# Extending the seven-product scheme to the last feed-forward groups: new weight slots, parking the residual in DRAM, and moved Vector steps

A Trainium2 kernel in raw Bass, reviewed for correctness before it was run.

## The reference

~~~python
import math
import jax, jax.numpy as jnp
from jax import lax
import numpy as np
D_MODEL = 2048
BATCH = 1
SEQ = 256
DEPTH = 1
SB_HEADS = 4
SB_HEAD_DIM = 256
SB_WIDTH = SB_HEADS * SB_HEAD_DIM
Q_BLOCK = 128
K_BLOCK = 128
GM_GROUPS = 4
GM_CHUNK = 128
GM_WIDTH = 512
GM_GROUP_DIM = GM_WIDTH // GM_GROUPS
S5_WIDTH = 512
S5_GROUP_DIM = 16
S5_GROUPS = S5_WIDTH // S5_GROUP_DIM
S5_STATE = 64
S5_DT_MIN = 1e-3
S5_DT_MAX = 1e-1
N_BRANCH = 3
MEM_LEN = 256
X_HEADS = 4
X_HEAD_DIM = 128
X_WIDTH = X_HEADS * X_HEAD_DIM
FFN_HIDDEN = ((8 * D_MODEL + 3 * 256 - 1) // (3 * 256)) * 256
RMS_EPS = 1e-6
OFF_Q = SB_WIDTH
OFF_K = OFF_Q + SB_WIDTH
OFF_V = OFF_K + SB_WIDTH
OFF_GM = OFF_V + 2 * GM_WIDTH
OFF_S5 = OFF_GM + S5_WIDTH
N_IN = OFF_S5 + N_BRANCH * D_MODEL
kernel_name = "hybrid_sb_gmlp_s5_gated_block"
def rms_norm(x, gain):
    xf = x.astype(jnp.float32)
    y = xf * lax.rsqrt(jnp.mean(xf * xf, axis=-1, keepdims=True) + RMS_EPS)
    return (y * gain.astype(jnp.float32)).astype(x.dtype)
def stick_breaking_attention(q, k, v):
    b, h, s, dh = q.shape
    nb = s // Q_BLOCK
    scale = dh ** -0.5
    kb_idx = jnp.arange(K_BLOCK)
    u_strict = (kb_idx[:, None] > kb_idx[None, :]).astype(jnp.float32)
    outs = []
    for i in range(nb):
        klen = (i + 1) * Q_BLOCK
        nkb = klen // K_BLOCK
        qi = q[:, :, i * Q_BLOCK:(i + 1) * Q_BLOCK]
        ki = k[:, :, :klen]
        vi = v[:, :, :klen]
        z = jnp.einsum('bhqd,bhkd->bhqk', qi, ki, preferred_element_type=jnp.float32) * scale
        qpos = i * Q_BLOCK + jnp.arange(Q_BLOCK)
        mask = jnp.arange(klen)[None, :] < qpos[:, None]
        ls_neg = jax.nn.log_sigmoid(-z)
        log_1m = jnp.where(mask, ls_neg, 0.0).reshape(b, h, Q_BLOCK, nkb, K_BLOCK)
        local = jnp.einsum('bhqcj,js->bhqcs', log_1m, u_strict)
        blk = jnp.sum(log_1m, axis=-1)
        c_idx = jnp.arange(nkb)
        m_strict = (c_idx[:, None] > c_idx[None, :]).astype(jnp.float32)
        carry = jnp.einsum('bhqc,cd->bhqd', blk, m_strict)
        log_w = (z + ls_neg).reshape(b, h, Q_BLOCK, nkb, K_BLOCK) + local + carry[..., None]
        w = jnp.where(mask, jnp.exp(log_w.reshape(b, h, Q_BLOCK, klen)), 0.0)
        o = jnp.einsum('bhqk,bhkd->bhqd', w.astype(v.dtype), vi, preferred_element_type=jnp.float32)
        outs.append(o.astype(v.dtype))
    return jnp.concatenate(outs, axis=2)
def spatial_gating(uv, v_gain, w_s, b_s):
    u, v = jnp.split(uv, 2, axis=-1)
    v = rms_norm(v, v_gain)
    b, s, _ = v.shape
    vc = v.reshape(b, s // GM_CHUNK, GM_CHUNK, GM_GROUPS, GM_GROUP_DIM)
    causal = jnp.tril(jnp.ones((GM_CHUNK, GM_CHUNK), dtype=bool))
    w = jnp.where(causal[None], w_s, 0.0).astype(v.dtype)
    mixed = jnp.einsum('gts,bcsgd->bctgd', w, vc) + b_s.T.astype(v.dtype)[None, None, :, :, None]
    return u * mixed.reshape(b, s, GM_WIDTH)
def _ssm_combine(left, right):
    a1r, a1i, b1r, b1i = left
    a2r, a2i, b2r, b2i = right
    return (a2r * a1r - a2i * a1i,
            a2r * a1i + a2i * a1r,
            a2r * b1r - a2i * b1i + b2r,
            a2r * b1i + a2i * b1r + b2i)
def s5_layer(u, lam_re, lam_im, log_dt, b_re, b_im, c_re, c_im, d_skip, w_glu):
    bsz, s, _ = u.shape
    f32 = jnp.float32
    ug = u.reshape(bsz, s, S5_GROUPS, S5_GROUP_DIM).astype(f32)
    lr, li = lam_re.astype(f32), lam_im.astype(f32)
    dt = jnp.exp(log_dt.astype(f32))[:, None]
    mag = jnp.exp(lr * dt)
    a_re, a_im = mag * jnp.cos(li * dt), mag * jnp.sin(li * dt)
    den = lr * lr + li * li
    x_ = a_re - 1.0
    f_re = (x_ * lr + a_im * li) / den
    f_im = (a_im * lr - x_ * li) / den
    br, bi = b_re.astype(f32), b_im.astype(f32)
    bb_re = f_re[..., None] * br - f_im[..., None] * bi
    bb_im = f_re[..., None] * bi + f_im[..., None] * br
    bu_re = jnp.einsum('bsgc,gnc->bsgn', ug, bb_re)
    bu_im = jnp.einsum('bsgc,gnc->bsgn', ug, bb_im)
    shp = (1, s, S5_GROUPS, S5_STATE)
    ar = jnp.broadcast_to(a_re[None, None], shp)
    ai = jnp.broadcast_to(a_im[None, None], shp)
    _, _, x_re, x_im = lax.associative_scan(_ssm_combine, (ar, ai, bu_re, bu_im), axis=1)
    y = (jnp.einsum('bsgn,gcn->bsgc', x_re, c_re.astype(f32))
         - jnp.einsum('bsgn,gcn->bsgc', x_im, c_im.astype(f32))
         + d_skip.astype(f32).reshape(S5_GROUPS, S5_GROUP_DIM) * ug)
    y = jax.nn.gelu(y.reshape(bsz, s, S5_WIDTH)).astype(u.dtype)
    a, g = jnp.split(y @ w_glu, 2, axis=-1)
    return a * jax.nn.sigmoid(g)
def memory_cross_attention(h, mem_n, w_q, w_kv, w_o):
    b, s, _ = h.shape
    q = (h @ w_q).reshape(b, s, X_HEADS, X_HEAD_DIM)
    k, v = jnp.split(mem_n @ w_kv, 2, axis=-1)
    k = k.reshape(b, MEM_LEN, X_HEADS, X_HEAD_DIM)
    v = v.reshape(b, MEM_LEN, X_HEADS, X_HEAD_DIM)
    z = jnp.einsum('bshd,bmhd->bhsm', q, k, preferred_element_type=jnp.float32) * (X_HEAD_DIM ** -0.5)
    p = jax.nn.softmax(z, axis=-1).astype(v.dtype)
    o = jnp.einsum('bhsm,bmhd->bshd', p, v)
    return o.reshape(b, s, X_WIDTH) @ w_o
def setup_inputs(seed: int = 0) -> dict:
    key = jax.random.key(seed)
    ks = jax.random.split(key, 32)
    L, D = DEPTH, D_MODEL
    def nrm(k, shape, fan_in):
        return jax.random.normal(k, shape, jnp.float32) * (fan_in ** -0.5)
    def gain(k, shape):
        return 1.0 + 0.02 * jax.random.normal(k, shape, jnp.float32)
    n_idx = jnp.arange(S5_STATE, dtype=jnp.float32)
    return {
        "x": jax.random.normal(ks[0], (BATCH, SEQ, D), jnp.float32),
        "mem": jax.random.normal(ks[1], (BATCH, MEM_LEN, D), jnp.float32),
        "mix_pre_gain": gain(ks[2], (L, D)),
        "mix_post_gain": gain(ks[3], (L, D)),
        "w_in": nrm(ks[4], (L, D, N_IN), D),
        "gm_v_gain": gain(ks[5], (L, GM_WIDTH)),
        "gm_w_s": nrm(ks[6], (L, GM_GROUPS, GM_CHUNK, GM_CHUNK), GM_CHUNK),
        "gm_b_s": gain(ks[7], (L, GM_GROUPS, GM_CHUNK)),
        "s5_lam_re": -0.5 + 0.01 * jax.random.normal(ks[8], (L, S5_GROUPS, S5_STATE), jnp.float32),
        "s5_lam_im": jnp.pi * n_idx + 0.01 * jax.random.normal(ks[9], (L, S5_GROUPS, S5_STATE), jnp.float32),
        "s5_log_dt": jax.random.uniform(ks[10], (L, S5_GROUPS), jnp.float32,
                                        minval=math.log(S5_DT_MIN), maxval=math.log(S5_DT_MAX)),
        "s5_b_re": nrm(ks[11], (L, S5_GROUPS, S5_STATE, S5_GROUP_DIM), 2 * S5_GROUP_DIM),
        "s5_b_im": nrm(ks[12], (L, S5_GROUPS, S5_STATE, S5_GROUP_DIM), 2 * S5_GROUP_DIM),
        "s5_c_re": nrm(ks[13], (L, S5_GROUPS, S5_GROUP_DIM, S5_STATE), 2 * S5_STATE),
        "s5_c_im": nrm(ks[14], (L, S5_GROUPS, S5_GROUP_DIM, S5_STATE), 2 * S5_STATE),
        "s5_d": jax.random.normal(ks[15], (L, S5_WIDTH), jnp.float32),
        "s5_w_glu": nrm(ks[16], (L, S5_WIDTH, 2 * S5_WIDTH), S5_WIDTH),
        "w_br_a": nrm(ks[17], (L, SB_WIDTH, D), SB_WIDTH),
        "w_br_b": nrm(ks[18], (L, GM_WIDTH, D), GM_WIDTH),
        "w_br_c": nrm(ks[19], (L, S5_WIDTH, D), S5_WIDTH),
        "w_out": nrm(ks[20], (L, D, D), D),
        "xattn_pre_gain": gain(ks[21], (L, D)),
        "xattn_post_gain": gain(ks[22], (L, D)),
        "mem_gain": gain(ks[23], (L, D)),
        "w_xq": nrm(ks[24], (L, D, X_WIDTH), D),
        "w_xkv": nrm(ks[25], (L, D, 2 * X_WIDTH), D),
        "w_xo": nrm(ks[26], (L, X_WIDTH, D), X_WIDTH),
        "ffn_pre_gain": gain(ks[27], (L, D)),
        "ffn_post_gain": gain(ks[28], (L, D)),
        "w_ffn_in": nrm(ks[29], (L, D, 2 * FFN_HIDDEN), D),
        "w_ffn_out": nrm(ks[30], (L, FFN_HIDDEN, D), FFN_HIDDEN),
    }
def reference(x, mem, mix_pre_gain, mix_post_gain, w_in, gm_v_gain, gm_w_s, gm_b_s,
              s5_lam_re, s5_lam_im, s5_log_dt, s5_b_re, s5_b_im, s5_c_re, s5_c_im, s5_d,
              s5_w_glu, w_br_a, w_br_b, w_br_c, w_out, xattn_pre_gain, xattn_post_gain,
              mem_gain, w_xq, w_xkv, w_xo, ffn_pre_gain, ffn_post_gain, w_ffn_in, w_ffn_out):
    b, s, d = x.shape
    for l in range(DEPTH):
        h = rms_norm(x, mix_pre_gain[l])
        proj = h @ w_in[l]
        q, k, v, gm_uv, s5_u, gates = jnp.split(proj, [OFF_Q, OFF_K, OFF_V, OFF_GM, OFF_S5], axis=-1)
        to_heads = lambda t: t.reshape(b, s, SB_HEADS, SB_HEAD_DIM).transpose(0, 2, 1, 3)
        y_a = stick_breaking_attention(to_heads(q), to_heads(k), to_heads(v))
        y_a = y_a.transpose(0, 2, 1, 3).reshape(b, s, SB_WIDTH) @ w_br_a[l]
        y_b = spatial_gating(jax.nn.gelu(gm_uv), gm_v_gain[l], gm_w_s[l], gm_b_s[l]) @ w_br_b[l]
        y_c = s5_layer(s5_u, s5_lam_re[l], s5_lam_im[l], s5_log_dt[l], s5_b_re[l], s5_b_im[l],
                       s5_c_re[l], s5_c_im[l], s5_d[l], s5_w_glu[l]) @ w_br_c[l]
        g = jax.nn.sigmoid(gates).reshape(b, s, N_BRANCH, d)
        merged = g[:, :, 0] * y_a + g[:, :, 1] * y_b + g[:, :, 2] * y_c
        x = x + rms_norm(merged @ w_out[l], mix_post_gain[l])
        h = rms_norm(x, xattn_pre_gain[l])
        m = rms_norm(mem, mem_gain[l])
        x = x + rms_norm(memory_cross_attention(h, m, w_xq[l], w_xkv[l], w_xo[l]), xattn_post_gain[l])
        h = rms_norm(x, ffn_pre_gain[l])
        gt, up = jnp.split(h @ w_ffn_in[l], 2, axis=-1)
        x = x + rms_norm((jax.nn.silu(gt) * up) @ w_ffn_out[l], ffn_post_gain[l])
    return x
_drawn_inputs = setup_inputs
def setup_inputs(seed=0):
    import zlib
    import numpy as np
    out = dict(_drawn_inputs(seed))
    spreads = {}
    factors = {'mix_pre_gain': 2.837,
     'mix_post_gain': 3.756,
     'gm_v_gain': 8.0,
     'gm_b_s': 6.261,
     's5_lam_re': 64.0,
     's5_lam_im': 33.648,
     's5_log_dt': 34.648,
     's5_b_re': 46.504,
     's5_b_im': 46.784,
     's5_c_re': 46.2,
     's5_c_im': 47.792,
     'xattn_pre_gain': 4.467,
     'xattn_post_gain': 13.451,
     'mem_gain': 3.202,
     'ffn_pre_gain': 11.316,
     'ffn_post_gain': 21.761}
    for name, (base, spread) in spreads.items():
        noise = np.random.default_rng([zlib.crc32(name.encode()), seed]).standard_normal(out[name].shape)
        drawn = base * np.exp(spread * noise) if base else spread * noise
        out[name] = __import__('jax').numpy.asarray(drawn.astype(out[name].dtype))
    for name, factor in factors.items():
        out[name] = (out[name] * factor).astype(out[name].dtype)
    return out
~~~

## The kernel before

This version passed the check below.

Parts that the change does not touch are left out, as marked.

~~~python
from contextlib import ExitStack
import math
import concourse.bass as bass
from concourse import mybir
F32 = mybir.dt.float32
F32R = mybir.dt.float32r
BF16 = mybir.dt.bfloat16
ACT = mybir.ActivationFunctionType
ALU = mybir.AluOpType
AX = mybir.AxisListType
P = 128
HALVES = 2
SEQ = P * HALVES
D = 2048
NC = 512
KT = D // P
UK = 2
RING = 4
CU = KT // UK
HEADS, HDIM = 4, 256
GROUPS, GCHUNK = 4, 128
S5_PAIRS, S5_TILES = 16, 4
STATE, GCH = 64, 16
XHEADS, XDIM = 4, 128
FFN = 5632
OFF_GATES = 3072 + 1024 + 512
OFF_S5 = 3072 + 1024
EPS = 1e-6
U_S5, U_PRE, U_PROJ, U_MID, U_GLU, U_GATE = 0, 8, 32, 96, 104, 108
U_BR, U_OUT, U_MK, U_XQ, U_MV = 172, 204, 236, 244, 252
U_XO, U_FI, U_FO, U_END = 260, 268, 444, 532
G_S5, G_PRE, G_PROJ, G_MID, G_GLU, G_GATE, G_BR, G_OUT, G_MK, G_XQ, G_MV, G_XO, G_FI, G_FO = (
    0, 1, 4, 12, 13, 15, 23, 35, 39, 40, 41, 42, 46, 47)
T_GLU, T_BR, T_X1 = 0, 2, 10
S_FI = U_FI + 12
B11, B12, B22, B21 = range(4)
PAIRS = (0, 0, 2, 2, 2, 2, 2, 2, 2, 1, 1)
EARLY_SLOTS, GROUP_SLOTS = 4, 2 if max(PAIRS) > 1 else 0
OUT_SLOTS = 3
SLOTS = RING + EARLY_SLOTS + GROUP_SLOTS + OUT_SLOTS
OUT_GROUPS = ((0, 1, 2), (0, 1, 2, 3))
SUMS = (0, 1, 2, 3)
SUMS_OF = ((1, 2), (3,))
LEAD = 2
class Body:
    def __init__(self, i, first, order):
        self.i, self.p, self.first, self.order = i, PAIRS[i] if i < 11 else 0, first, order
        self.end = first + len(order)
        self.last = {kind: first + n for n, (kind, _) in enumerate(order)}
        if i > 10:
            return
        self.gates_end = first + sum(kind != "up" for kind, _ in order[:order.index(("up", 2 * PAIRS[i - 1] if i > 1 else 4))])
def segment(i):
    n0 = 2 * PAIRS[i - 1]
# ... lines 55 to 57 left out
def out_segment(m):
    groups = range(len(OUT_GROUPS[m]), 11)
    plain = [(f"n{n}", UK * g + k) for g in groups[:-2] for n in range(2) for k in range(UK)]
    plain += [(f"n{n}", UK * groups[-2] + k) for n in range(2) for k in range(2 * UK)]
    products = [(kind, g) for g in OUT_GROUPS[m] for kind in ("P1", "P2", "P5", "P7", "P6", "P3", "P4")]
    return spread(plain, products, len(plain) - 4 - 4 * m, 6 - 2 * m)
def spread(plain, products, n, lead):
    order, done = [], 0
    for k, product in enumerate(products):
        upto = lead + (k + 1) * (n - lead) // (len(products) + 1)
        order += plain[done:upto] + [product]
        done = upto
    return order + plain[done:]
def late_units():
    steps, bodies, wanted = [], [], []
    def now():
        return S_FI + len(steps)
    for i in range(1, 14):
        order = segment(i) if i < 12 else out_segment(i - 12)
        if i != 11:
            bodies.append(Body(i, now(), order))
        else:
            s_fo = now() + len(order)
        at = {what: now() + n for n, what in enumerate(order)}
        for kind, g in order:
            if kind in ("gate", "up"):
                steps.append([(kind, i - 1, g), 0, []])
                continue
            if kind in ("n0", "n1"):
                steps.append([("out", 2 * (i - 12) + int(kind[1]), g), 0, []])
                continue
            b11, b12, b22, b21 = [("block", i, g, n) for n in range(4)]
            v = now()
            steps.append([{"P2": b21, "P3": b22, "P7": b12}.get(kind, b11), 0, []])
            if kind == "P5":
                wanted.append((max(at["P1", g] + 1, v - 2), b11, b12, b11, at["P1", g] + 1, v))
            if kind == "P6":
                wanted.append((max(at["P5", g] + 1, v - 2), b11, b22, b11, at["P5", g] + 1, v))
            if kind == "P7":
                wanted.append((max(at["P5", g] + 1, v - 2), b12, b22, b12, 0, v))
            if kind == "P4":
                wanted.append((max(at["P6", g] + 1, v - 2), b11, b21, b11, at["P6", g] + 1, v))
    for number, (v, dst, minuend, subtrahend, splits, product) in enumerate(sorted(wanted, key=lambda w: w[0]), 1):
        steps[v - S_FI][2].append((dst, minuend, subtrahend, splits, number))
        steps[product - S_FI][1] = number
    first, last = {}, {}
    for n, (key, _, sums) in enumerate(steps):
        for k in [key] + [k for t in sums for k in t[:3]]:
            first.setdefault(k, S_FI + n)
            last[k] = S_FI + n
    outs = bodies[10:]
    half = outs[1].last["P4"]
    free = [S_FI - RING + 1 + k for k in range(RING)] + [0] * (SLOTS - RING - OUT_SLOTS) + [s_fo + 1] * OUT_SLOTS
    rounds = [S_FI // RING] * RING + [0] * (SLOTS - RING)
    loads, place = [], {}
    for key in sorted(first, key=lambda k: first[k]):
        slots = list(range(RING))
        if last[key] < bodies[9].end:
            slots += range(RING, RING + EARLY_SLOTS)
        if bodies[1].first + 2 * RING <= first[key] and last[key] < bodies[7].end:
            slots += range(RING + EARLY_SLOTS, SLOTS - OUT_SLOTS)
        if first[key] >= s_fo + 8 and last[key] < half:
            slots += range(SLOTS - OUT_SLOTS + (last[key] >= outs[0].last["P1"]), SLOTS)
        slot = min(slots, key=lambda k: free[k])
        assert free[slot] <= first[key]
        rounds[slot] += 1
        place[key] = slot, rounds[slot] * 16
        loads.append((key, slot, free[slot]))
        free[slot] = last[key] + 1
    plan = {}
    for n, (key, t, sums) in enumerate(steps):
        plan[S_FI + n] = place[key] + (t, [tuple(place[k] for k in a[:3]) + a[3:] for a in sums])
    return loads, plan, bodies[:10], outs, half, s_fo, now()
LATE_LOADS, LATE_STEPS, BODIES, OUTS, HALF, S_FO, S_END = late_units()
COUNT = [sum(p > 0 for p in PAIRS[:i + 1]) for i in range(11)]
N_X, N_GM, N_Y1, N_MEM, N_X1, N_Y2, N_X2, N_Y3 = range(8)
C_MIX, C_XAT, C_MEM, C_FFN, C_LRE, C_LIM, C_LDT, C_D, C_BS, C_END = 0, 16, 32, 48, 64, 80, 96, 112, 116, 120
OUT_PARTS = ((0, 0, 1024), (0, 1024, 2048), (1, 0, 512), (1, 512, 1024), (1, 1024, 1536), (1, 1536, 2048))
TWO_PI = 2 * math.pi
PI_A = 6.28125
PI_B = 0.0019350051879882812
PI_C = TWO_PI - PI_A - PI_B
ROUND = 1.5 * 2 ** 23
PI_MAX = 3.1415925
# ... lines 142 to 154 left out
def trunk(nc, units, x, x_t, mem, mem_t, columns, gm_ws_t, s5_b_t, s5_c_t, gm_v_gain,
          mix_post_gain, xattn_post_gain, ffn_post_gain, out):
    with ExitStack() as ctx:
        base = (nc.sbuf_base + 31) // 32 * 32
        KB = 1024
        def at(name, kb, shape, dt=F32):
            return nc.alloc_sbuf_tensor_at(name, [P] + shape, dt, offset=base + int(kb * KB))
        def ps(name, shape):
            return ctx.enter_context(nc.psum_tensor(name, shape, F32))
        def sem(name):
            return ctx.enter_context(nc.semaphore(name))
        raw = at("raw", 0, [RING, UK, NC])
        late_raw = [raw[:, k] for k in range(RING)] + [at(f"raw{kb}", kb, [UK, NC])[:] for kb in (112, 116, 156, 160) + ((104, 148) if GROUP_SLOTS else ()) + (56, 64, 68)]
        w_hi = at("w_hi", 16, [RING, UK, NC], F32R)
        w_lo = at("w_lo", 32, [RING, UK, NC], F32R)
        xT_hi = at("xT_hi", 48, [KT, SEQ], F32R)
        xT_lo = at("xT_lo", 64, [KT, SEQ], F32R)
        x_raw = at("x_raw", 80, [KT, SEQ])
        x_tok = at("x_tok", 96, [HALVES, D])
        proj = at("proj", 80, [32, HALVES, P])
        yaT_hi = at("yaT_hi", 80, [8, SEQ], F32R)
        yaT_lo = at("yaT_lo", 88, [8, SEQ], F32R)
        ycT_hi = at("ycT_hi", 96, [4, SEQ], F32R)
        ycT_lo = at("ycT_lo", 100, [4, SEQ], F32R)
        gT_hi = at("gT_hi", 112, [4, SEQ], F32R)
# ... lines 180 to 243 left out
        pT = at("pT", 168, [XHEADS, 2, SEQ])
        oT_hi = at("oT_hi", 176, [XHEADS, SEQ], F32R)
        oT_lo = at("oT_lo", 196, [XHEADS, SEQ], F32R)
        xsm = at("xsm", 200, [4, XHEADS * HALVES])
        hT_hi = at("hT_hi", 80, [FFN // P, SEQ], F32R)
        hT_lo = at("hT_lo", 124, [FFN // P, SEQ], F32R)
        silu_g = at("silu_g", 168, [HALVES, NC])
        hb = at("hb", 172, [HALVES, NC])
        hT_st = at("hT_st", 176, [HALVES, 4, 4, 32])
        h_blk = at("h_blk", 196, [HALVES, 4, 4, 32])
        xg = at("xg", 140, [HALVES, 4, 4, P])
        S_f = at("S_f", 176, [4, 2, P])
        S_hi = [at(f"S_hi{g}", kb, [4, 2, P], F32R) for g, kb in enumerate((120, 108))]
        S_lo = [at(f"S_lo{g}", kb, [4, 2, P], F32R) for g, kb in enumerate((164, 152))]
        e_sb = at("e_sb", 200, [NC])
        h_f = [at(f"h_f{k}", kb, [4, SEQ]) for k, kb in enumerate((164, 48, 48, 60, 60)[:len(SUMS)])]
        H_f = [at(f"H_f{k}", kb, [4, 2, P]) for k, kb in enumerate((120, 52, 52, 52, 52)[:len(SUMS)])]
        H_hi = [at(f"H_hi{k}", kb, [4, 2, P], F32R) for k, kb in enumerate((72, 168, 176))]
        H_lo = [at(f"H_lo{k}", kb, [4, 2, P], F32R) for k, kb in enumerate((76, 172, 196))]
        H_hi, H_lo = H_hi + H_hi[:1], H_lo + H_lo[:1]
        yg3 = at("yg3", 48, [HALVES, D])
        post_gain3 = at("post_gain3", 64, [D])
        junk = at("junk", 202.5, [NC])
        ident = at("ident", 204.5, [P])
        lt = at("lt", 205, [P])
        gt = at("gt", 205.5, [P])
# ... lines 270 to 275 left out
        halfpi = at("halfpi", 207.75, [1])
        scrap = at("scrap", 207.78125, [4])
        warm = at("warm", 164, [NC], BF16)
        acc = ps("acc", [P, HALVES, NC])
        side = ps("side", [P, 4, NC])
        tr = ps("tr", [P, 2, NC])
        def bank(b, h):
            return acc[:, h] if b == 0 else tr[:, h] if b == 3 else side[:, 2 * (b - 1) + h]
        def gate_bank(i, h):
            return acc[:, h] if i % 2 == 0 else tr[:, h]
        def up_bank(i, h):
            return side[:, h] if i % 2 == 0 else side[:, 2 + h]
        w_landed = [sem(f"w_landed{i}") for i in range(SLOTS)]
        hi_ready, lo_ready, unit_used = sem("hi_ready"), sem("lo_ready"), sem("unit_used")
        acc0_full = sem("acc0_full")
        acc_taken = [sem("acc0_taken"), sem("acc1_taken")]
        turned, turn_hi, turn_lo = sem("turned"), sem("turn_hi"), sem("turn_lo")
        inv_ready, rstd_ready = sem("inv_ready"), sem("rstd_ready")
        act_own, dve_own, pool_own = sem("act_own"), sem("dve_own"), sem("pool_own")
        xT_landed = [sem(f"xT_landed{i}") for i in range(CU)]
        x_landed = [sem(f"x_landed{i}") for i in range(4)]
        xT_hi_ready, xT_lo_ready, mT_hi_ready, mT_lo_ready = (
            sem("xT_hi_ready"), sem("xT_lo_ready"), sem("mT_hi_ready"), sem("mT_lo_ready"))
        x_squared = sem("x_squared")
        const_ready, warm_ready, cols_landed = sem("const_ready"), sem("warm_ready"), sem("cols_landed")
# ... lines 301 to 325 left out
            sem("t_ready"), sem("p1_copied"), sem("u_part"), sem("u_done"), sem("silu_ready"), sem("up_taken"))
        u2_seeded, p5_copied, up0_seeded, gate1_seeded, up1_seeded = (
            sem("u2_seeded"), sem("p5_copied"), sem("up0_seeded"), sem("gate1_seeded"), sem("up1_seeded"))
        hs_ready, hs_hi, hs_lo = sem("hs_ready"), sem("hs_hi"), sem("hs_lo")
        hT_turned, hT_hi_ready, hT_ready = sem("hT_turned"), sem("hT_hi_ready"), sem("hT_ready")
        y2_part, y2_std, x2_turned, x2_hi, x2_lo = (
            sem("y2_part"), sem("y2_std"), sem("x2_turned"), sem("x2_hi"), sem("x2_lo"))
        squared, x1_ready, x2_ready = sem("squared"), sem("x1_ready"), sem("x2_ready")
        k_turned, kx_ready, q_turned, qx_ready = sem("k_turned"), sem("kx_ready"), sem("q_turned"), sem("qx_ready")
        xz_done, xmax_ready, xexp_done, xp_ready, p_turned, pT_ready, xo_done, xo_hi, xo_lo = (
            sem("xz_done"), sem("xmax_ready"), sem("xexp_done"), sem("xp_ready"), sem("p_turned"),
            sem("pT_ready"), sem("xo_done"), sem("xo_hi"), sem("xo_lo"))
        last_seeded, y3_part, y3_std, out_ready, out_landed = sem("last_seeded"), sem("y3_part"), sem("y3_std"), sem("out_ready"), sem("out_landed")
        block = ctx.enter_context(nc.Block())
        x_v = x[0].rearrange("(h p) d -> p h d", p=P)
        mem_v = mem[0].rearrange("(h p) d -> p h d", p=P)
        out_v = out[0].rearrange("(h p) d -> p h d", p=P)
        @block.sync
        def _(sp_):
            def load(u, slot):
                if not isinstance(u, int) or u >= RING:
                    sp_.wait_ge(lo_ready, u - (RING - 1))
                src = units[u] if isinstance(u, int) else units[bass.ds(u, 1)].rearrange("o p n -> (o p) n")
                sp_.dma_start(raw[:, slot].rearrange("p a b -> p (a b)"), src).then_inc(w_landed[slot], 16)
            def load_x_turned(j):
                sp_.dma_start(x_raw[:, UK * j:UK * (j + 1)].rearrange("p k t -> p (k t)"), x_t[j]).then_inc(xT_landed[j], 16)
            def load_x(n):
                sp_.dma_start(x_tok[:, :, n * NC:(n + 1) * NC], x_v[:, :, n * NC:(n + 1) * NC]).then_inc(x_landed[n], 16)
            sp_.dma_start(raw[:, 0, 0], units[0][:, 0:NC]).then_inc(wa_landed[0], 16)
            sp_.dma_start(x_raw[:, 1], x_t[0][:, SEQ:]).then_inc(xT_landed[0], 16)
            sp_.dma_start(raw[:, 0, 1], units[0][:, NC:]).then_inc(w_landed[0], 16)
            sp_.dma_start(x_raw[:, 2], x_t[1][:, 0:SEQ]).then_inc(xa_landed[1], 16)
            sp_.dma_start(raw[:, 1, 0], units[1][:, 0:NC]).then_inc(wa_landed[1], 16)
            sp_.dma_start(x_raw[:, 3], x_t[1][:, SEQ:]).then_inc(xT_landed[1], 16)
            sp_.dma_start(raw[:, 1, 1], units[1][:, NC:]).then_inc(w_landed[1], 16)
            for j in range(2, RING):
                load_x_turned(j)
# ... lines 363 to 372 left out
            for n, (key, slot, splits) in enumerate(LATE_LOADS):
                if splits:
                    sp_.wait_ge(lo_ready, splits)
                elif slot < RING + EARLY_SLOTS:
                    sp_.wait_ge(x2_ready, 8)
                elif slot < SLOTS - OUT_SLOTS:
                    sp_.wait_ge(s_lo, 2)
                if splits == S_FO + 1:
                    sp_.wait_ge(unit_used, S_FO)
                sp_.dma_start(late_raw[slot].rearrange("p a b -> p (a b)"), units[S_FI + n]).then_inc(w_landed[slot], 16)
            for k, (h, c0, c1) in enumerate(OUT_PARTS):
                sp_.wait_ge(out_ready, k + 1)
                sp_.dma_start(out_v[:, h, c0:c1], xres[:, h, c0:c1]).then_inc(out_landed, 16)
            sp_.wait_ge(out_landed, 16 * len(OUT_PARTS))
        @block.gpsimd
        def _(pool):
# ... lines 389 to 403 left out
            g.memset(sinT[:, :, 0:1], 0.0).then_inc(table_seeded, 1)
            pool.wait_ge(x_landed[3], 16)
            g.dma_start(B_all[:], s5_b_t).then_inc(b_landed, 16)
            g.dma_start(C_all[:], s5_c_t).then_inc(c_landed, 16)
# ... lines 408 to 410 left out
            for h in range(HALVES):
                pool.wait_ge(acc_taken[h], G_S5 + 1)
            pool.wait_ge(b_landed, 16)
            stage_s5(0)
            with pool.Fori(1, S5_TILES) as i:
                pool.wait_ge(s5_turned, i)
                pool.wait_ge(s5_bu, i)
                stage_s5(i)
            def stage_qk(i):
# ... lines 420 to 430 left out
            for h in range(HALVES):
                pool.wait_ge(acc_taken[h], G_MID)
            pool.wait_ge(gT_ready, 4)
            stage_qk(0)
            stage_v(0)
            load_ws(0)
            pool.wait_ge(qk_blocked, 1)
            spread_qk(qk_blk0)
            stage_qk(1)
            for i in range(1, HEADS):
                pool.wait_ge(qk_blocked, i + 1)
                pool.wait_ge(z_done, i)
                spread_qk(qk_blk)
                if i + 1 < HEADS:
                    stage_qk(i + 1)
                pool.wait_ge(ya_done, i)
                stage_v(i)
                pool.wait_ge(wsT_ready, i)
                load_ws(i)
            pool.wait_ge(yb_lo, 4)
            pool.wait_ge(ya_lo, 4)
            g.dma_start(xres[:], x_v).then_inc(xres_landed, 16)
            pool.wait_ge(mg_ready, 4)
            g.dma_start(m_raw[:], mem_t).then_inc(m_raw_landed, 16)
            g.dma_start(mq[:], mem_v).then_inc(mq_landed, 16)
            g.dma_start(post_gain[:], mix_post_gain[0:1].to_broadcast([P, D])).then_inc(gain_landed, 16)
            for h in range(HALVES):
                pool.wait_ge(acc_taken[h], G_OUT + 4)
            g.dma_start(post_gain[:], xattn_post_gain[0:1].to_broadcast([P, D])).then_inc(gain_landed, 16)
            def spread_blocks(i):
                pool.wait_ge(h_blocked, i)
                if i > 1:
                    pool.wait_ge(hT_ready, i - 1)
                for a in range(4):
                    for b in range(4):
                        g.dma_start(hT_st[32 * a:32 * a + 32, :, b].rearrange("p h k c -> p h (k c)"),
                                    h_blk[32 * b:32 * b + 32, :, a].rearrange("p h k c -> p h (k c)")).then_inc(hT_turned, 16)
            spread_blocks(1)
            for i in range(2, 12):
                spread_blocks(i)
            pool.wait_ge(unit_used, S_FO)
            pool.wait_ge(lo_ready, HALF)
            g.dma_start(post_gain3[:], ffn_post_gain[0:1].to_broadcast([P, D])).then_inc(gain_landed, 16)
        @block.scalar
        def _(act):
            own = Chain(act, act_own)
            a_ = nc.scalar
            def r_of(n, h):
                return rstd[:, n, h:h + 1]
            def split(ub, qb, j):
                u = ub + j
                if isinstance(u, int) and u >= U_END:
                    return
                act.wait_ge(w_landed[j % RING], (qb + j // RING + 1) * 16)
                if not isinstance(u, int) or u >= RING:
                    act.wait_ge(unit_used, u - (RING - 1))
                a_.activation(w_hi[:, j % RING], raw[:, j % RING], ACT.Copy).then_inc(hi_ready, 1)
            def split_first(j, need, dst=w_hi):
                act.wait_ge(w_landed[j % RING], (U_FI // RING + j // RING + 1) * 16)
                act.wait_ge(unit_used, need)
                a_.activation(dst[:, j % RING], raw[:, j % RING], ACT.Copy).then_inc(hi_ready, 1)
            def split_late(v):
                if v >= S_END:
# ... lines 494 to 497 left out
                else:
                    act.wait_ge(w_landed[slot], landed)
                act.wait_ge(unit_used, v - (RING - 1))
                a_.activation(w_hi[:, v % RING], late_raw[slot], ACT.Copy).then_inc(hi_ready, 1)
            def wait_acc(h, g, u_last):
                if h == 0:
# ... lines 504 to 558 left out
            for j in range(2):
                act.wait_ge(xa_landed[j], 16)
                a_.activation(xT_hi[:, 2 * j], x_raw[:, 2 * j], ACT.Copy, scale=cols[:, C_MIX + 2 * j:C_MIX + 2 * j + 1]).then_inc(first_hi, 1)
                act.wait_ge(wa_landed[j], 16)
                a_.activation(w_hi[:, j, 0], raw[:, j, 0], ACT.Copy).then_inc(first_hi, 1)
                act.wait_ge(xT_landed[j], 16)
                a_.activation(xT_hi[:, 2 * j + 1], x_raw[:, 2 * j + 1], ACT.Copy,
                              scale=cols[:, C_MIX + 2 * j + 1:C_MIX + 2 * j + 2]).then_inc(xT_hi_ready, 1)
                act.wait_ge(w_landed[j], 16)
                a_.activation(w_hi[:, j, 1], raw[:, j, 1], ACT.Copy).then_inc(hi_ready, 1)
            for j in range(2, RING):
                x_hi(j)
# ... lines 571 to 583 left out
            act.dma_start(vgain[:], gm_v_gain[0:1].to_broadcast([P, NC])).then_inc(vgain_landed, 16)
            def gate_chunks(ub, qb, g, slot, n, step, accs=(0, 3)):
                for j in range(CU * n):
                    step(j)
# ... lines 588 to 768 left out
            for j in range(4, 8):
                act.wait_ge(w_landed[j % RING], (q_xo + 2) * 16)
                act.wait_ge(unit_used, U_XO)
                a_.activation(w_hi2[:, j % RING], raw[:, j % RING], ACT.Copy).then_inc(hi_ready, 1)
            split_first(0, U_XO + 1)
            for h in range(HALVES):
# ... lines 775 to 800 left out
            split_first(10, U_FI + 3)
            act.wait_ge(x2_ready, 8)
            for n in range(2):
                square_quarter(N_X2, n, 26 + 2 * n)
            split_first(11, U_FI + 4)
            for n in range(2, 4):
                square_quarter(N_X2, n, 26 + 2 * n)
            root(N_X2, 5)
            act.wait_ge(rstd_ready, 6)
            def gate_half(i):
                for h in range(HALVES):
                    wait_acc(h, i * 2 + G_FI, i * 16 + (U_FI + 7))
                    a_.activation(silu_g[:, h], acc[:, h], ACT.Silu, scale=r_of(N_X2, h)).then_inc(acc_taken[h], 1)
            def s_hi_part(g):
                act.wait_ge(s_ready, g + 1)
                if g == 1:
                    act.wait_ge(unit_used, U_FI + 8)
                a_.activation(S_hi[g][:].rearrange("p m q t -> p (m q t)"), S_f[:].rearrange("p m q t -> p (m q t)"),
                              ACT.Copy).then_inc(s_hi, 1)
            gate_half(0)
            for v in range(S_FI - RING, S_FI):
                split_late(v + RING)
            def gate_silu(i):
                act.wait_ge(unit_used, BODIES[i].gates_end if i < 10 else BODIES[9].end + CU - 2 * PAIRS[10])
                act.wait_ge(up_taken, 2 * i)
                for h in range(HALVES):
                    a_.activation(silu_g[:, h], gate_bank(i, h), ACT.Silu, scale=r_of(N_X2, h)).then_inc(silu_ready, 1)
            for b in BODIES:
                i = b.i
# ... lines 830 to 877 left out
            for m, b in enumerate(OUTS):
                sums_at = {b.first + b.order.index(("P5", SUMS[k])) - 5: k for k in SUMS_OF[m]}
                for v in range(b.first, b.end):
# ... lines 881 to 902 left out
                    split_late(v + RING)
            act.wait_ge(y3_part, 1)
            for h in range(HALVES):
                y3_square(3, h, bank(1, h))
                a_.activation(rstd[:, N_Y3, h:h + 1], ss[:, N_Y3 % 4, h, 3:4], ACT.Sqrt, scale=1.0 / D,
                              bias=inv[:, N_Y3, h:h + 1]).then_inc(y3_std, 1)
        @block.vector
        def _(dve):
            own = Chain(dve, dve_own)
            v_ = nc.vector
            def split(ub, j):
# ... lines 914 to 917 left out
                dve.wait_ge(hi_ready, u + 1)
                v_.tensor_tensor(w_lo[:, s], raw[:, s], w_hi[:, s].bitcast(F32), ALU.subtract).then_inc(lo_ready, 1)
            def split_at(slot, v, hi=w_hi, lo=w_lo):
                dve.wait_ge(hi_ready, v + 1)
                v_.tensor_tensor(lo[:, v % RING], late_raw[slot], hi[:, v % RING].bitcast(F32), ALU.subtract).then_inc(lo_ready, 1)
            def split_first(j, hi=w_hi, lo=w_lo):
                split_at(j % RING, U_FI + j, hi, lo)
            def split_late(v):
# ... lines 926 to 928 left out
                for (dst, _), (minuend, m_landed), (subtrahend, s_landed), splits, number in sums:
                    dve.wait_ge(w_landed[minuend], m_landed)
                    dve.wait_ge(w_landed[subtrahend], s_landed)
                    if splits:
                        dve.wait_ge(lo_ready, splits)
                    if number > 1:
                        dve.wait_ge(t_ready, number - 1)
                    v_.tensor_tensor(late_raw[dst], late_raw[minuend], late_raw[subtrahend], ALU.subtract).then_inc(t_ready, 1)
                split_at(slot, v)
            def wait_acc(h, g, u_last):
# ... lines 939 to 1001 left out
            for j in range(2):
# ... lines 1003 to 1006 left out
                dve.wait_ge(first_hi, 2 * j + 2)
                v_.tensor_tensor(w_lo[:, j, 0], raw[:, j, 0], w_hi[:, j, 0].bitcast(F32), ALU.subtract).then_inc(first_lo, 1)
                dve.wait_ge(xT_hi_ready, j + 1)
                v_.scalar_tensor_tensor(xT_lo[:, 2 * j + 1], x_raw[:, 2 * j + 1], cols[:, C_MIX + 2 * j + 1:C_MIX + 2 * j + 2],
                                        xT_hi[:, 2 * j + 1].bitcast(F32), ALU.mult, ALU.subtract).then_inc(xT_lo_ready, 1)
                dve.wait_ge(hi_ready, j + 1)
                v_.tensor_tensor(w_lo[:, j, 1], raw[:, j, 1], w_hi[:, j, 1].bitcast(F32), ALU.subtract).then_inc(lo_ready, 1)
            for j in range(2, RING):
                dve.wait_ge(xT_landed[j], 16)
# ... lines 1016 to 1026 left out
            def s5_angles(step):
# ... lines 1028 to 1035 left out
                else:
                    reduce_angle(ang[:], sinA[:])
                    own.link(v_.tensor_scalar(ang[:], ang[:], PI_MAX, -PI_MAX, ALU.min, ALU.max))
                    v_.scalar_tensor_tensor(cosA[:], ang[:], -1.0, ang[:], ALU.mult, ALU.max).then_inc(prm_ang, 1)
            def s5_magnitude(step):
                if step == 0:
# ... lines 1042 to 1055 left out
            def table_level(k, parts):
                L = 1 << k
# ... lines 1058 to 1302 left out
            for j in range(CU):
                if j == 0:
                    dve.wait_ge(rstd_ready, 3)
                    dve.wait_ge(xres_landed, 16)
                if 1 <= j < 5:
                    residual(j - 1, yg, N_Y1, x1_ready, G_MK)
# ... lines 1309 to 1323 left out
            MX, NB, SUM, INV = range(4)
# ... lines 1325 to 1359 left out
            def x2_update(h, n):
                dve.wait_ge(acc_taken[h], G_XO + n + 1)
                q = slice(n * NC, (n + 1) * NC)
                v_.scalar_tensor_tensor(xres[:, h, q], yg[:, h, q], rstd[:, N_Y2, h:h + 1], xres[:, h, q],
                                        ALU.mult, ALU.add).then_inc(x2_ready, 1)
            def x2_scale(h, n):
                dve.wait_ge(x2_turned, 4 * h + n + 1)
# ... lines 1367 to 1426 left out
            def x_sums_lo(g):
                dve.wait_ge(s_hi, g + 1)
                v_.tensor_tensor(S_lo[g][:].rearrange("p m q t -> p (m q t)"), S_f[:].rearrange("p m q t -> p (m q t)"),
                                 S_hi[g][:].rearrange("p m q t -> p (m q t)").bitcast(F32), ALU.subtract).then_inc(s_lo, 1)
            def hidden_product(i):
                if i == 0:
# ... lines 1433 to 1435 left out
                else:
                    dve.wait_ge(silu_ready, 2 * i)
                    dve.wait_ge(h_blocked, i)
                dve.wait_ge(unit_used, BODIES[i].end if i < 10 else S_FO)
                for h in range(HALVES):
                    v_.scalar_tensor_tensor(hb[:, h], up_bank(i, h), rstd[:, N_X2, h:h + 1], silu_g[:, h],
# ... lines 1442 to 1453 left out
            for v in range(S_FI - RING, S_FI):
                split_late(v + RING)
            for b in BODIES:
                i = b.i
                for v in range(b.first, b.end):
                    if i == 1 and v == b.first:
                        x_sums(0)
                    if i == 1 and v == b.first + 2:
                        x_sums_lo(0)
                    if i == 1 and v == b.first + 3:
                        dve.wait_ge(s_lo, 1)
                        x_sums(1)
                    if i > 1 and v == b.first:
                        hidden_product(i - 2)
                    if i > 2 and v == b.first + 3:
                        hidden_lo(i - 2)
                    if i == 2 and v == b.first + 1:
                        x_sums_lo(1)
                    if i > 1 and v == b.first + 6:
                        hidden_turn(i - 1)
                    if b.p and v == b.last["P6"]:
                        dve.wait_ge(unit_used, v + 1)
                        dve.wait_ge(p5_copied, COUNT[i])
                        v_.tensor_tensor(up_bank(i, 0), up_bank(i, 1), e_sb[:], ALU.add).then_inc(up0_seeded, 1)
                    if b.p and v == b.last["P7"] + 1:
                        dve.wait_ge(gate1_seeded, COUNT[i])
                        v_.tensor_tensor(up_bank(i, 1), up_bank(i, 1), e_sb[:], ALU.add).then_inc(up1_seeded, 1)
                    split_late(v + RING)
            def hidden_sums(k):
                own.link(v_.tensor_tensor(h_f[k][:].rearrange("p k t -> p (k t)"),
                                          hT_hi[:, 4 * SUMS[k]:4 * SUMS[k] + 4].rearrange("p k t -> p (k t)").bitcast(F32),
# ... lines 1485 to 1513 left out
            for m, b in enumerate(OUTS):
# ... lines 1515 to 1517 left out
                for v in range(b.first, b.end):
# ... lines 1519 to 1548 left out
                        y3_sum(1)
                    if m == 1 and v == b.last["P4"] + 2:
                        dve.wait_ge(u_done, 2)
                        dve.wait_ge(unit_used, b.last["P4"] + 1)
                        for h in range(HALVES):
                            v_.tensor_tensor(bank(1, h), bank(1, h), y3_part_of(3, h), ALU.add).then_inc(last_seeded, 1)
                    if m == 1 and v in (b.end - 4, b.end - 3):
                        y3_gained(v - b.end + 4)
                    split_late(v + RING)
            y3_gained(2)
            own.link(v_.tensor_reduce(inv[:, N_Y3], ss[:, N_Y3 % 4, :, 0:3], AX.X, ALU.add))
            v_.tensor_scalar(inv[:, N_Y3], inv[:, N_Y3], 1.0 / D, EPS, ALU.mult, ALU.add).then_inc(y3_part, 1)
            for h in range(HALVES):
                dve.wait_ge(squared, 41 + h)
                own.link(v_.tensor_tensor(yg3[:, h, 3 * NC:], bank(1, h), post_gain3[:, 3 * NC:], ALU.mult))
                dve.wait_ge(y3_std, h + 1)
                own.link(v_.reciprocal(rstd[:, N_Y3, h:h + 1], rstd[:, N_Y3, h:h + 1]))
                for half, c0, c1 in OUT_PARTS:
                    if half == h:
                        v_.scalar_tensor_tensor(xres[:, h, c0:c1], yg3[:, h, c0:c1], rstd[:, N_Y3, h:h + 1],
                                                xres[:, h, c0:c1], ALU.mult, ALU.add).then_inc(out_ready, 1)
        @block.tensor
        def _(pe):
            def chunk(ub, j0, g, units, hi, lo, side_step=None, first=True, last=True, k0=0, b=0, lag=1):
                for j in range(units):
# ... lines 1574 to 1770 left out
            def x2_turn(h, n):
                pe.wait_ge(x2_ready, 4 * h + n + 1)
                if 2 <= 4 * h + n < 4:
                    pe.wait_ge(x2_scaled, 4 * h + n - 1)
# ... lines 1775 to 1779 left out
                tt.then_inc(x2_turned, 1)
            def half_unit(b, h, hi, lo, kt0, whi, wlo, begin, end, between=None):
                tok = slice(h * P, (h + 1) * P)
                for k in range(UK):
# ... lines 1784 to 1888 left out
            for m, b in enumerate(OUTS):
                seen = set()
                for v, (kind, g) in enumerate(b.order[:-4] if m else b.order, b.first):
                    begin = kind not in seen
                    seen.add(kind)
                    if kind == "n0":
                        if begin and m == 0:
                            pe.wait_ge(silu_ready, 20)
                        if begin and m == 1:
                            for h in range(HALVES):
                                pe.wait_ge(acc_taken[h], G_FO + 1)
                        pe.wait_ge(hT_ready, max(g // 2 + 1, 9))
                        late_unit(v, [bank(0, h) for h in range(HALVES)], g, begin, hT_hi, hT_lo)
                    if kind == "n1":
                        if begin and m == 0:
                            pe.wait_ge(up_taken, 22)
                        if begin and m == 1:
                            for h in range(HALVES):
                                pe.wait_ge(acc_taken[h], G_FO + 2)
                        pe.wait_ge(hT_ready, max(g // 2 + 1, 9))
                        late_unit(v, [bank(1, h) for h in range(HALVES)], g, begin, hT_hi, hT_lo)
                    if kind == "P1":
# ... lines 1911 to 1924 left out
                    if kind == "P4":
                        late_product(v, acc[:, 1], *h_block(g, 1, 1), False)
            pe.wait_ge(last_seeded, 2)
            for h in range(HALVES):
                tok = slice(h * P, (h + 1) * P)
# ... lines 1930 to 1941 left out
def kernel(**inputs):
# ... lines 1943 to 2009 left out
    for name, a in laid.items():
        a = _np.ascontiguousarray(a)
        arrays[f"in_{name}"] = a
        args.append(nc.dram_tensor(f"in_{name}", a.shape, _mybir.dt.from_np(a.dtype), kind="ExternalInput").ap())
    args.append(nc.dram_tensor("out_0", (1, SEQ, D), F32, kind="ExternalOutput").ap())
# ... lines 2015 to 2018 left out
~~~

## The change

The change runs two seven-product pairs in every feed-forward group from 2 to 10, where the last two groups had only one. To free SBUF, the residual `xres` is stored to the output tensor once `x2_ready` is complete. Its 16 KB then hold `S_hi[1]`, `S_lo[1]` and four weight slots, and it is read back before the final update. The out-phase slots share landing semaphores with earlier slots. The hidden-product, low-part and turn steps, and the `P7` difference, move to fit the denser schedule.

~~~diff
--- before.py
+++ after.py
@@ -33,12 +33,12 @@
     0, 1, 4, 12, 13, 15, 23, 35, 39, 40, 41, 42, 46, 47)
 T_GLU, T_BR, T_X1 = 0, 2, 10
 S_FI = U_FI + 12
 B11, B12, B22, B21 = range(4)
-PAIRS = (0, 0, 2, 2, 2, 2, 2, 2, 2, 1, 1)
-EARLY_SLOTS, GROUP_SLOTS = 4, 2 if max(PAIRS) > 1 else 0
-OUT_SLOTS = 3
-SLOTS = RING + EARLY_SLOTS + GROUP_SLOTS + OUT_SLOTS
+PAIRS = (0, 0, 2, 2, 2, 2, 2, 2, 2, 2, 2)
+EARLY_SLOTS, GROUP_SLOTS, HELD_SLOTS = 4, 4, 2
+OUT_SLOTS = 5
+SLOTS = RING + EARLY_SLOTS + GROUP_SLOTS + HELD_SLOTS + OUT_SLOTS
 OUT_GROUPS = ((0, 1, 2), (0, 1, 2, 3))
 SUMS = (0, 1, 2, 3)
 SUMS_OF = ((1, 2), (3,))
 LEAD = 2
@@ -67,8 +67,10 @@
         upto = lead + (k + 1) * (n - lead) // (len(products) + 1)
         order += plain[done:upto] + [product]
         done = upto
     return order + plain[done:]
+def sem_of(slot):
+    return slot if slot < SLOTS - OUT_SLOTS else slot - SLOTS + OUT_SLOTS + RING
 def late_units():
     steps, bodies, wanted = [], [], []
     def now():
         return S_FI + len(steps)
@@ -93,9 +95,9 @@
                 wanted.append((max(at["P1", g] + 1, v - 2), b11, b12, b11, at["P1", g] + 1, v))
             if kind == "P6":
                 wanted.append((max(at["P5", g] + 1, v - 2), b11, b22, b11, at["P5", g] + 1, v))
             if kind == "P7":
-                wanted.append((max(at["P5", g] + 1, v - 2), b12, b22, b12, 0, v))
+                wanted.append((max(at["P5", g] - 1, v - 3) if i < 12 else max(at["P5", g] + 1, v - 2), b12, b22, b12, 0, v))
             if kind == "P4":
                 wanted.append((max(at["P6", g] + 1, v - 2), b11, b21, b11, at["P6", g] + 1, v))
     for number, (v, dst, minuend, subtrahend, splits, product) in enumerate(sorted(wanted, key=lambda w: w[0]), 1):
         steps[v - S_FI][2].append((dst, minuend, subtrahend, splits, number))
@@ -113,16 +115,19 @@
     for key in sorted(first, key=lambda k: first[k]):
         slots = list(range(RING))
         if last[key] < bodies[9].end:
             slots += range(RING, RING + EARLY_SLOTS)
-        if bodies[1].first + 2 * RING <= first[key] and last[key] < bodies[7].end:
-            slots += range(RING + EARLY_SLOTS, SLOTS - OUT_SLOTS)
+        if bodies[1].first + 2 * RING <= first[key]:
+            group = RING + EARLY_SLOTS
+            slots += range(group, group + 2) if last[key] < bodies[7].end else ()
+            slots += range(group + 2, group + 4) if last[key] < bodies[8].end else ()
+            slots += range(group + GROUP_SLOTS, group + GROUP_SLOTS + HELD_SLOTS) if last[key] < half else ()
         if first[key] >= s_fo + 8 and last[key] < half:
             slots += range(SLOTS - OUT_SLOTS + (last[key] >= outs[0].last["P1"]), SLOTS)
         slot = min(slots, key=lambda k: free[k])
         assert free[slot] <= first[key]
-        rounds[slot] += 1
-        place[key] = slot, rounds[slot] * 16
+        rounds[sem_of(slot)] += 1
+        place[key] = slot, rounds[sem_of(slot)] * 16
         loads.append((key, slot, free[slot]))
         free[slot] = last[key] + 1
     plan = {}
     for n, (key, t, sums) in enumerate(steps):
@@ -163,9 +168,9 @@
             return ctx.enter_context(nc.psum_tensor(name, shape, F32))
         def sem(name):
             return ctx.enter_context(nc.semaphore(name))
         raw = at("raw", 0, [RING, UK, NC])
-        late_raw = [raw[:, k] for k in range(RING)] + [at(f"raw{kb}", kb, [UK, NC])[:] for kb in (112, 116, 156, 160) + ((104, 148) if GROUP_SLOTS else ()) + (56, 64, 68)]
+        late_raw = [raw[:, k] for k in range(RING)] + [at(f"raw{kb}", kb, [UK, NC])[:] for kb in (112, 116, 156, 160, 104, 148, 108, 152, 188, 192, 56, 64, 68, 180, 184)]
         w_hi = at("w_hi", 16, [RING, UK, NC], F32R)
         w_lo = at("w_lo", 32, [RING, UK, NC], F32R)
         xT_hi = at("xT_hi", 48, [KT, SEQ], F32R)
         xT_lo = at("xT_lo", 64, [KT, SEQ], F32R)
@@ -252,10 +257,10 @@
         hT_st = at("hT_st", 176, [HALVES, 4, 4, 32])
         h_blk = at("h_blk", 196, [HALVES, 4, 4, 32])
         xg = at("xg", 140, [HALVES, 4, 4, P])
         S_f = at("S_f", 176, [4, 2, P])
-        S_hi = [at(f"S_hi{g}", kb, [4, 2, P], F32R) for g, kb in enumerate((120, 108))]
-        S_lo = [at(f"S_lo{g}", kb, [4, 2, P], F32R) for g, kb in enumerate((164, 152))]
+        S_hi = [at(f"S_hi{g}", kb, [4, 2, P], F32R) for g, kb in enumerate((120, 180))]
+        S_lo = [at(f"S_lo{g}", kb, [4, 2, P], F32R) for g, kb in enumerate((164, 184))]
         e_sb = at("e_sb", 200, [NC])
         h_f = [at(f"h_f{k}", kb, [4, SEQ]) for k, kb in enumerate((164, 48, 48, 60, 60)[:len(SUMS)])]
         H_f = [at(f"H_f{k}", kb, [4, 2, P]) for k, kb in enumerate((120, 52, 52, 52, 52)[:len(SUMS)])]
         H_hi = [at(f"H_hi{k}", kb, [4, 2, P], F32R) for k, kb in enumerate((72, 168, 176))]
@@ -284,9 +289,10 @@
         def gate_bank(i, h):
             return acc[:, h] if i % 2 == 0 else tr[:, h]
         def up_bank(i, h):
             return side[:, h] if i % 2 == 0 else side[:, 2 + h]
-        w_landed = [sem(f"w_landed{i}") for i in range(SLOTS)]
+        w_landed = [sem(f"w_landed{i}") for i in range(SLOTS - OUT_SLOTS)]
+        w_landed += w_landed[RING:RING + OUT_SLOTS]
         hi_ready, lo_ready, unit_used = sem("hi_ready"), sem("lo_ready"), sem("unit_used")
         acc0_full = sem("acc0_full")
         acc_taken = [sem("acc0_taken"), sem("acc1_taken")]
         turned, turn_hi, turn_lo = sem("turned"), sem("turn_hi"), sem("turn_lo")
@@ -334,9 +340,9 @@
         k_turned, kx_ready, q_turned, qx_ready = sem("k_turned"), sem("kx_ready"), sem("q_turned"), sem("qx_ready")
         xz_done, xmax_ready, xexp_done, xp_ready, p_turned, pT_ready, xo_done, xo_hi, xo_lo = (
             sem("xz_done"), sem("xmax_ready"), sem("xexp_done"), sem("xp_ready"), sem("p_turned"),
             sem("pT_ready"), sem("xo_done"), sem("xo_hi"), sem("xo_lo"))
-        last_seeded, y3_part, y3_std, out_ready, out_landed = sem("last_seeded"), sem("y3_part"), sem("y3_std"), sem("out_ready"), sem("out_landed")
+        out_held, last_seeded, y3_part, y3_std, out_ready, out_landed = sem("out_held"), sem("last_seeded"), sem("y3_part"), sem("y3_std"), sem("out_ready"), sem("out_landed")
         block = ctx.enter_context(nc.Block())
         x_v = x[0].rearrange("(h p) d -> p h d", p=P)
         mem_v = mem[0].rearrange("(h p) d -> p h d", p=P)
         out_v = out[0].rearrange("(h p) d -> p h d", p=P)
@@ -464,14 +470,18 @@
                 for a in range(4):
                     for b in range(4):
                         g.dma_start(hT_st[32 * a:32 * a + 32, :, b].rearrange("p h k c -> p h (k c)"),
                                     h_blk[32 * b:32 * b + 32, :, a].rearrange("p h k c -> p h (k c)")).then_inc(hT_turned, 16)
+            pool.wait_ge(x2_ready, 8)
+            g.dma_start(out_v, xres[:]).then_inc(out_held, 16)
             spread_blocks(1)
             for i in range(2, 12):
                 spread_blocks(i)
             pool.wait_ge(unit_used, S_FO)
             pool.wait_ge(lo_ready, HALF)
             g.dma_start(post_gain3[:], ffn_post_gain[0:1].to_broadcast([P, D])).then_inc(gain_landed, 16)
+            pool.wait_ge(out_held, 16)
+            g.dma_start(xres[:], out_v).then_inc(xres_landed, 16)
         @block.scalar
         def _(act):
             own = Chain(act, act_own)
             a_ = nc.scalar
@@ -813,8 +823,9 @@
                     a_.activation(silu_g[:, h], acc[:, h], ACT.Silu, scale=r_of(N_X2, h)).then_inc(acc_taken[h], 1)
             def s_hi_part(g):
                 act.wait_ge(s_ready, g + 1)
                 if g == 1:
+                    act.wait_ge(out_held, 16)
                     act.wait_ge(unit_used, U_FI + 8)
                 a_.activation(S_hi[g][:].rearrange("p m q t -> p (m q t)"), S_f[:].rearrange("p m q t -> p (m q t)"),
                               ACT.Copy).then_inc(s_hi, 1)
             gate_half(0)
@@ -1462,15 +1473,15 @@
                         x_sums_lo(0)
                     if i == 1 and v == b.first + 3:
                         dve.wait_ge(s_lo, 1)
                         x_sums(1)
-                    if i > 1 and v == b.first:
+                    if i > 1 and v == b.first + (i > 2):
                         hidden_product(i - 2)
-                    if i > 2 and v == b.first + 3:
+                    if i > 2 and v == b.first + (10 if PAIRS[i - 1] > 1 else 4):
                         hidden_lo(i - 2)
                     if i == 2 and v == b.first + 1:
                         x_sums_lo(1)
-                    if i > 1 and v == b.first + 6:
+                    if i > 1 and v == b.first + (12 if i > 2 and PAIRS[i - 1] > 1 else 6):
                         hidden_turn(i - 1)
                     if b.p and v == b.last["P6"]:
                         dve.wait_ge(unit_used, v + 1)
                         dve.wait_ge(p5_copied, COUNT[i])
@@ -1557,8 +1568,9 @@
                     split_late(v + RING)
             y3_gained(2)
             own.link(v_.tensor_reduce(inv[:, N_Y3], ss[:, N_Y3 % 4, :, 0:3], AX.X, ALU.add))
             v_.tensor_scalar(inv[:, N_Y3], inv[:, N_Y3], 1.0 / D, EPS, ALU.mult, ALU.add).then_inc(y3_part, 1)
+            dve.wait_ge(xres_landed, 32)
             for h in range(HALVES):
                 dve.wait_ge(squared, 41 + h)
                 own.link(v_.tensor_tensor(yg3[:, h, 3 * NC:], bank(1, h), post_gain3[:, 3 * NC:], ALU.mult))
                 dve.wait_ge(y3_std, h + 1)
~~~

## The check

The check is the build for the chip, then a run in the instruction-level simulator with its race detector on. The run must end, and the outputs must be finite and agree with the reference within bounds. The ways it can end:

A. it passes
B. a data race: two accesses to the same memory (SBUF, PSUM or DRAM) that nothing orders, a PSUM bank conflict among them
C. a semaphore race: a wait that different increments can meet, or an increment or clear that is not ordered with a wait and can change what the wait sees
D. deadlock or hang: instructions wait on each other for ever, whether the build finds the cycle, the simulator stops, or the run times out
E. NaN or inf turns up in an output or on the way
F. wrong values: finite, but they differ from the reference by more than the check allows
G. a read of memory that was never written or still holds another tile's data, or an access out of bounds
H. the build refuses the kernel: no space, an operand or instruction that the hardware rules do not allow, or a check of the builder such as low-precision accumulation
I. the chip stops the program with an error

## The review, before the run

**Residual parking (largest new hazard).** `hT_st` ends at 180 KB and `h_blk` starts at 196, so `xres` evidently fills 180–196.
- The store waits `x2_ready, 8`, so all eight `x2_update` writes precede it.
- The first overwrite is `S_hi[1]` at 180, behind `act.wait_ge(out_held, 16)` and `unit_used, U_FI + 8`. The second wait covers PE's transposes, and ACT's own square reads are covered by its earlier `act.wait_ge(rstd_ready, 6)`.
- `S_lo[1]` at 184 follows through `s_hi`. Slots 188 and 192 follow through `sp_.wait_ge(s_lo, 2)`.
- Out slots 180 and 184 start with `free = s_fo + 1`, so SP also waits `unit_used, S_FO`. PE has then finished with `S_hi[1]` and `S_lo[1]`.

**Reload.** Pool waits `unit_used, S_FO`, `lo_ready, HALF` and `out_held, 16`. Every held or out slot requires `last[key] < half`, so DVE's last read is done, and ACT's before it. DVE waits `xres_landed, 32`, which is 16 from the original load plus 16. The final stores follow `out_ready`, so the reload has finished reading `out_v`. The Trainium skill's DMA page says only a completion semaphore orders dependent DMAs, and each such pair has one.

**Slot table.** 4+4+4+2+5 = 19 slots, and `late_raw` lists 4+15.
- 104/148 are hidden group 6's `hT_hi`/`hT_lo`, and 108/152 are group 7's.
- The limits `bodies[7].end` and `bodies[8].end` are the ends of segments 8 and 9. Those parts are written one segment later, in 9 and 10.
- ACT's split of the next segment's fourth unit waits for PE to finish the old segment. That implies DVE's old reads are done.
- 108 and 152 no longer hold S, and their first load waits `s_lo, 2`.

**Allocation assert.** A two-pair segment has at most eight live blocks plus one plain unit. Segment 10 can use ring 4 + early 4 + held 2 = 10 slots, as many as segments 2–8 had before. `free[slot] <= first[key]` should hold.

**Shared semaphores.** `sem_of` maps slots 14–18 to 4–8, matching `w_landed[RING:RING + OUT_SLOTS]`. Rounds are counted per semaphore. The early and group keys end by segment 10. The first out load follows `lo_ready, S_FO + 1`, hence after every earlier landing was awaited. The Trainium skill's warning about two DMAs in flight on one semaphore does not apply.

**Semaphore count.** It grows by two: 13 to 14 landing semaphores, plus `out_held`. The skill gives 256 per core. The full count is not visible.

**`P7` difference.** It overwrites `b12`, which `P5`'s difference reads at `max(P1+1, P5-2)`. The new step is at least `P5-1`. It is late enough if one unit lies between `P1` and `P5`, which two pairs taken kind by kind provide. On a tie the stable sort keeps `P5` first, and `t_ready` chains the sums.

**Moved DVE steps.** For i ≥ 3 the segments hold 8 plain + 14 products = 22 units, so offsets 1, 10 and 12 exist.
- Product at +1: DVE must first split `first+4`, which needs PE only past unit `first`. `LEAD = 2` should keep that unit plain, so the waits on `up_taken` close no cycle.
- Low part at +10 still precedes turn at +12, so `h_blk`, `hT_st` and `hb` are reused in the old order.
- Group 2 keeps 0 and 6, so `S_f` under `hT_st` stays safe.

**Least trusted place.** Segment 11 shrinks from 12 units to 8, and the DVE and ACT code for it is not shown. A fixed offset of 8 or more would skip a step and hang PE on `hT_ready` or `silu_ready`. The visible ACT wait uses `CU - 2 * PAIRS[10]`, which gives 4 and fits. The old body offsets of 0, 3 and 6 would fit too.

**Numerics.** Two more groups use arithmetic that groups 2–8 already passed with.

Chances: A 0.66, B 0.08, C 0.03, D 0.12, E 0.01, F 0.04, G 0.01, H 0.04, I 0.01.

Forecast: A

## The result

The version passed the check. It also gave the right result on a Trainium2 chip.

## Which parts matter

Each of these was run through the same check:

- the change without its part at lines 97 to 124 (from `wanted.append((max(at["P5", g] + 1, v - 2), b12, b22, b12, 0, v))`) of the kernel before: failed with a data race ("RaceCondition: Single-core race (core 0) / READ(raw56_60) without proper synchronization with prior op WRITE(raw56_60) that updates w_landed4 to 224, but this READ only waited on w_landed4 >= 208. The prior op is SDMA packets on HWDGE queue of SP (qSPDynamicHW) engines 0,1,2,3,4,5,6,7,8,9,10,11,12,13,14,15 (#467 on engine 0). / Prior Instruction I-617 :  SP DMACopy wait:S[unit_used]>=498 out=[dt.float32@raw56_60_set:[[1024, 128], [1, 1024]]] in=[dt.float32@in_units_set+59244544:[[1024, 128], [1, 1024]]] queue=qSPDynamicHW mode=Copy oob_is_err=True cce_op")
- the change without its part at lines 474 to 817 (from `@block.scalar`) of the kernel before: failed with a data race ("RaceCondition: Single-core race (core 0) / WRITE(S_hi1_154) without proper synchronization with prior op READ(xres_124) that updates out_held to 16, but this WRITE only waited on out_held >= 0. The prior op is SDMA packets on SWDGE queue 0 (qPoolDynamic) engines 0,1,2,3,4,5,6,7,8,9,10,11,12,13,14,15 (#75 on engine 0). / Prior Instruction I-943 :  PL DMACopy wait:S[x2_ready]>=8 out=[dt.float32@out_0_set:[[2048, 128], [262144, 2], [1, 2048]]] in=[dt.float32@xres_124_set:[[4096, 128], [2048, 2], [1, 2048]]] queue=qPoolDynamic mode=Copy oob_is_err=True cce_o")

## Why

The full change passed, and two runs with a part left out show which orderings carry weight.

**Shared landing semaphores.** The five out-phase slots no longer have semaphores of their own: `w_landed += w_landed[RING:RING + OUT_SLOTS]`. Slot 14, at 56 KB, therefore counts on `w_landed4`; `sem_of(14)` is 14 − 19 + 5 + 4 = 4. The plan must go on from the count that early slot 4 left, and `place[key] = slot, rounds[sem_of(slot)] * 16` does this.

Without the part at lines 97 to 124, `rounds[slot]` starts slot 14 at zero, so its first planned wait is 16. The run failed on a read of `raw56_60`: the load raises `w_landed4` to 224, while the reader had waited only for 208. Those numbers fit thirteen early loads and a fourteenth from the out slot. A target of 16 had long been met.

Sharing also needs the earlier loads to have landed before the first out load is issued. `if splits == S_FO + 1:` followed by `sp_.wait_ge(unit_used, S_FO)` provides that. The load printed in the message carries `wait:S[unit_used]>=498`.

**Handing over the residual's bytes.** `xres` is stored after `pool.wait_ge(x2_ready, 8)`. `S_hi[1]`, now at 180 KB, overwrites part of it behind `act.wait_ge(out_held, 16)`. `S_lo[1]` follows through `s_hi`. Slots 188 and 192 follow through `sp_.wait_ge(s_lo, 2)`, so ACT's single wait covers them too.

Without the part at lines 474 to 817, the run failed with a write of `S_hi1` against the store's read of `xres`, "only waited on out_held >= 0". `s_ready` and `unit_used` say nothing about a DMA still reading. By its line range, that part also holds the reload at the end of the gpsimd block. The race was reported first, so the run says nothing about the reload alone.

**Bringing it back.** The reload waits `unit_used, S_FO`, `lo_ready, HALF` and `out_held, 16`. The first ends PE's reads of `S_hi[1]` and `S_lo[1]`. The second ends DVE's reads of held and out slots, since these require `last[key] < half`. The third makes the parked copy complete in DRAM. DVE waits `xres_landed, 32`: 16 from the first load and 16 from the reload. A wait for 16 there would already be met and would let the final update read old slot data (not run). The final stores follow `out_ready`, so they cannot overtake the reload's read of `out_v`.

**Schedule.** The printed `S_FO` of 498 fixes the unit count. `S_FI` is 280, which leaves 218 units: 4 in segment 1, 30 in segment 2, 8 × 22 in segments 3 to 10 and 8 in segment 11. Offsets 1, 10 and 12 therefore exist in every body that uses them.

**Slot limits.** Slots 104/148 end with segment 8 and slots 108/152 with segment 9, one segment before hidden groups 6 and 7 need those bytes. One segment more would risk a load over `hT_hi` or `hT_lo` (not run).

**Not settled.** The first left-out part also holds the new `P7` step and the slot limits, and its message concerns only the count. The moved Vector steps were not isolated by any run. Whether the two extra pairs make the kernel faster is not shown.

## On a chip

The version also gave the right result on a Trainium2 chip, so the main question after a simulator pass is answered for that run by the result itself. One right run does not prove the DMA hand-overs under every timing; for those, the case rests on the waits in the code and on the Trainium skill's page "DMA: Bandwidth & Descriptors", which says that data has landed only once the full completion count has arrived. Speed on the chip is not shown.

## The review in hindsight

The forecast was right, and two steps decided it. The review tied the first overwrite of the parked residual to `act.wait_ge(out_held, 16)`. It also checked that `sem_of` matches `w_landed[RING:RING + OUT_SLOTS]`, with "Rounds are counted per semaphore". The two runs with a part left out broke at just these places, each with a data race.

Its inference that "`xres` evidently fills 180–196" is borne out where it matters most: the message reports a write of `S_hi1` against a read of `xres`. Its count of 22 units for i ≥ 3 and 8 for segment 11 agrees with the 498 printed for `S_FO`.

It placed the least trust in segment 11, because the code there is not shown. That was a fair reserve; the full run's pass shows no hang or wrong value there, and no run isolates it. A sharper review could have added what the hand-over's single ACT wait carries: `S_lo[1]` and slots 188 and 192 have no wait of their own on `out_held`. The review listed that chain but did not say that one missing line would open all of it.

## What to carry to other kernels

When several buffers come to share one completion semaphore, check that the planned wait values count loads per semaphore and not per buffer, and, unless each wait takes the total of the loads in flight, that each load on it has landed before the next one on it is issued. A count begun afresh is already met by the earlier loads, as the race on `w_landed4` showed. When a buffer is saved by DMA so that its bytes can be used again, the first compute instruction that overwrites them must be ordered after the save's own completion, as by a wait on it: a wait that shows the data was written, or that compute readers are done, does not cover the DMA's read. Then follow every later user of those bytes back to that one wait.
